# A change to a kernel

A Trainium2 kernel in raw Bass for eight cores. Each change is traced through the code before it is run; then its result is given, and at the end why.

## The inputs

From the reference program:

~~~python
D_MODEL = 1024
BATCH = 1
SEQ = 512
DEPTH = 2
N_HEADS = 16
D_NOPE = 64
D_V = 64
D_CQ = 256
D_CKV = 128
IDX_HEADS = 8
IDX_DIM = 64
TOPK_MAX = 256
Q_BLOCK = 128
W_IN_COLS = D_CQ + D_CKV + IDX_DIM + IDX_HEADS
CONV_WIDTH = 31
D_FF = 4 * D_MODEL
NUM_BUCKETS = 32
MAX_EXACT = 16
MAX_DISTANCE = 128
EPS = 1e-6
N_ATTN_LAYERS = (DEPTH + 1) // 2
N_CONV_LAYERS = DEPTH // 2
kernel_name = "dsa_conformer_interleaved_hybrid"
_drawn_inputs = setup_inputs
def setup_inputs(seed: int = 0) -> dict:
    key = jax.random.key(seed)
    ks = iter(jax.random.split(key, 32))
    nrm = lambda shape, scale: jax.random.normal(next(ks), shape, jnp.float32) * scale
    gain = lambda shape: 1.0 + 0.05 * jax.random.normal(next(ks), shape, jnp.float32)
    nA, nB, D = N_ATTN_LAYERS, N_CONV_LAYERS, D_MODEL
    return {
        "x": nrm((BATCH, SEQ, D), 1.0),
        "norm_mix": gain((DEPTH, D)),
        "norm_mlp": gain((DEPTH, D)),
        "norm_final": gain((D,)),
        "rel_bias": nrm((NUM_BUCKETS, N_HEADS), 0.5),
        "attn_w_in": nrm((nA, D, W_IN_COLS), D ** -0.5),
        "attn_q_norm": gain((nA, D_CQ)),
        "attn_kv_norm": gain((nA, D_CKV)),
        "attn_kidx_norm": gain((nA, IDX_DIM)),
        "attn_w_qidx": nrm((nA, D_CQ, IDX_HEADS * IDX_DIM), D_CQ ** -0.5),
        "attn_w_uq": nrm((nA, D_CQ, N_HEADS * D_NOPE), D_CQ ** -0.5),
        "attn_w_uk": nrm((nA, D_CKV, N_HEADS, D_NOPE), D_CKV ** -0.5),
        "attn_w_uv": nrm((nA, D_CKV, N_HEADS, D_V), D_CKV ** -0.5),
        "attn_w_o": nrm((nA, N_HEADS * D_V, D), (N_HEADS * D_V) ** -0.5),
        "conv_w_pw1": nrm((nB, D, 2 * D), D ** -0.5),
        "conv_b_pw1": nrm((nB, 2 * D), 0.02),
        "conv_w_dw": nrm((nB, CONV_WIDTH, D), CONV_WIDTH ** -0.5),
        "conv_b_dw": nrm((nB, D), 0.02),
        "conv_ln_g": gain((nB, D)),
        "conv_ln_b": nrm((nB, D), 0.02),
        "conv_w_pw2": nrm((nB, D, D), D ** -0.5),
        "conv_b_pw2": nrm((nB, D), 0.02),
        "mlp_w_up": nrm((DEPTH, D, D_FF), D ** -0.5),
        "mlp_w_down": nrm((DEPTH, D_FF, D), D_FF ** -0.5),
    }
def setup_inputs(seed=0):
    import zlib
    import numpy as np
    out = dict(_drawn_inputs(seed))
    spreads = {}
    factors = {'attn_kv_norm': 3.133,
     'conv_b_pw1': 6.557,
     'conv_b_dw': 3.889,
     'conv_ln_b': 7.811,
     'conv_b_pw2': 4.455,
     'conv_ln_g': 3.833}
    for name, (base, spread) in spreads.items():
        noise = np.random.default_rng([zlib.crc32(name.encode()), seed]).standard_normal(out[name].shape)
        drawn = base * np.exp(spread * noise) if base else spread * noise
        out[name] = __import__('jax').numpy.asarray(drawn.astype(out[name].dtype))
    for name, factor in factors.items():
        out[name] = (out[name] * factor).astype(out[name].dtype)
    return out
~~~

## The kernel

This version passes the check below. Parts that the changes do not touch are left out, as marked.

~~~python
from contextlib import ExitStack
import concourse.bass as bass
from concourse import mybir
from concourse.alu_op_type import AluOpType as ALU
F32 = mybir.dt.float32
ACT = mybir.ActivationFunctionType
AXIS = mybir.AxisListType
CORES = 8
P = 128
SEQ, D, D_FF = 512, 1024, 4096
KT = D // P
HEADS, D_HEAD = 16, 64
# ... lines 13 to 19 stand in the diff
EPS = 1e-6
MASKED, NOT_YET, TAKEN = -1e30, -3e38, -3.4e38
OWN = SEQ // CORES
HALO = 32
ROWS = OWN + HALO
KB = SEQ // P
NEAR = SEQ - ROWS - MAX_DISTANCE
BAND = SEQ - NEAR
REV = ROWS - 1 + BAND
X_PARTS = ((0, 1), (1, 2), (2, 4), (4, 6), (6, 7), (7, 8))
X_PART = tuple(i for i, (first, end) in enumerate(X_PARTS) for _ in range(first, end))
# ... lines 31 to 38 left out
RING, EARLY = 18, 10
def mlp_chunk(layer, kind, j):
    first = (C_MLP0, C_MLP1)[layer]
    if kind == "up":
        return first + (4 * j if j < 2 else 8 * j - 8)
    return first + min(8 * j + 12, 8 * GROUPS - 4 * (GROUPS - j))
V_MIX0, V_MLP0, V_MIX1, V_MLP1, V_QN, V_BDW, V_LNG, V_LNB, V_DW = 0, 8, 16, 24, 32, 34, 42, 50, 58
# ... lines 46 to 60 stand in the diff
    with ctx:
        def sb(name, shape, dt=F32):
            return ctx.enter_context(nc.sbuf_tensor(name, shape, dt))
        def sem(name):
            return ctx.enter_context(nc.semaphore(name))
        ring = sb("ring", [P, RING, CHUNK])
        attn_b = sb("attn_b", [P, 4096])
# ... lines 68 to 74 stand in the diff
        ps = ctx.enter_context(nc.psum_tensor("ps", [P, 8, 512], F32))
        def tiles(ap, n):
            return ap.rearrange("p (k n) -> p k n", n=n)
        attn_a = ring[:, EARLY:RING, :].rearrange("p c n -> p (c n)")
        band = tiles(attn_a[0:ROWS, 0:HEADS * BAND], BAND)
# ... lines 80 to 95 stand in the diff
        caus = sc[0:ROWS, 4608:5120]
        rows_rsum = tiles(sc[:, 512:704], ROWS)
        sqk, ssum = tiles(sc[:, 0:1024], SEQ), sc[:, 1024:1536]
        junk = sc[:, 2304:3328]
        relb, onehot, revs = sc[0:NB, 3328:3344], sc[0:NB, 3344:3344 + REV], sc[0:HEADS, 3840:3840 + REV]
# ... lines 101 to 108 left out
        uT, conv, dev, dsq = tiles(sc[:, 4096:4864], ROWS), sc[:, 0:512], sc[:, 512:1024], sc[:, 1024:1536]
        act_taps, tap_sums, products = ([t[:, 512 * i:512 * i + 512].rearrange("p (m j n) -> p m j n", m=2, n=OWN) for i in r]
                                        for t, r in ((attn_b, range(ACT_PLACES)), (attn_b, range(ACT_PLACES, ACT_PLACES + 2)),
                                                     (sa, range(2))))
        z, sz, squares = sc[:, 2560:3072], sc[:, 3072:3584], sc[:, 2560:3584]
# ... lines 114 to 121 stand in the diff
        rsum = tiles(sc[0:ROWS, 704:960], P)
        ms, rr = [small[0:ROWS, 120 + i:121 + i] for i in range(4)], [small[0:ROWS, 124 + i:125 + i] for i in range(4)]
# ... lines 124 to 144 stand in the diff
                "halo_mm", "chain", "glu_mm", "glu_own_rdy", "glu_halo_rdy", "gate_rdy", "u_rdy", "ut_mm", "tap", "mean_mm",
                "dev_rdy", "dsq_rdy", "var_mm", "z_rdy", "silu_rdy", "table_rdy", "act_taps_rdy",
                "conv_rdy", "val_mm", "val_rdy", "inv_rdy", "root_rdy", "ones_rdy", "y_rdy", "nfin_in",
                "batch_summed", "parts_rdy", "pick_rdy", "pick_mm", "rr2_rdy"))
        x_in = [sem(f"x_in{i}") for i in range(len(X_PARTS))]
        ring_in = [sem(f"ring_in{i}") for i in range(RING)]
        def col(v, k=0):
            return vec[:, v + k:v + k + 1]
# ... lines 153 to 165 left out
        def slot_free(sp, c):
            if c >= RING:
                sp.wait_ge(used, c - RING + 1)
            elif c >= EARLY + 6:
                sp.wait_ge(pv_mm, HEADS // 2)
# ... lines 171 to 189 stand in the diff
            sp.dma_start(rev_dram.ap(), revs).then_inc(rev_out, 16)
            sp.wait_ge(rev_out, 16)
            skewed = bass.AP(tensor=rev_dram, offset=0, ap=[[1, ROWS], [REV, HEADS], [1, BAND]])
            sp.dma_start(band[:, :, :], skewed).then_inc(band_in, 16)
            for c in range(CHUNKS):
                slot_free(sp, c)
                sp.dma_start(at(c), weights[c]).then_inc(ring_in[c % RING], 16)
                if c == C_MLP0 + 12:
                    sp.wait_ge(x_rdy, 2)
                    sp.dma_start(bp2, b_pw2).then_inc(bias_in, 16)
                    sp.dma_start(nfin, norm_final.to_broadcast([OWN, D])).then_inc(nfin_in, 16)
            sp.wait_ge(y_rdy, 2)
            sp.dma_start(out, y).then_inc(out_done, 16)
            sp.wait_ge(out_done, 16)
        @block.gpsimd
        def _(pool):
            pool.memset(ident[:, :], 0.0).then_inc(const_rdy, 1)
            pool.memset(ones[:, :], 1.0).then_inc(const_rdy, 1)
            pool.wait_ge(const_rdy, 2)
            pool.affine_select(out=ident[:, :], in_=ident[:, :], compare_op=ALU.not_equal, fill=1.0, base=0,
                               pattern=[[-1, P]], channel_multiplier=1).then_inc(const_rdy, 1)
            for k in range(KT):
                pool.wait_ge(sqk_rdy, k + 1)
                if k == 0:
                    pool.tensor_scalar(ssum, sqk[:, 0, :], 1.0, 1.0, ALU.mult, ALU.mult).then_inc(ssum_add, 1)
# ... lines 215 to 220 stand in the diff
                pool.tensor_tensor(lg[:, h, NEAR:SEQ], lg[:, h, NEAR:SEQ], band[:, h, :], ALU.add).then_inc(bias_added, 1)
        @block.scalar
        def _(act):
            roots = [0]
            def square_root(dst, src):
                roots[0] += 1
                act.wait_ge(inv_rdy, roots[0])
                act.activation(dst, src, ACT.Sqrt).then_inc(root_rdy, 1)
            act.dma_start(gain[:, :], first_gain).then_inc(gain_in, 16)
            act.dma_start(relb, rel_bias).then_inc(rel_in, 16)
            act.dma_start(onehot, buckets).then_inc(rel_in, 16)
            def load_table(function):
                tables[0] += 1
                act.activation(small[:, 231:232], ones[:, 0:1], function).then_inc(table_rdy, 1)
# ... lines 235 to 296 stand in the diff
                    act.activation(lg[:, t, :], lg[:, t, :], ACT.Exp, bias=nmax[:, t:t + 1],
                                   accum_out=sums[:, t:t + 1]).then_inc(ex_rdy, 1)
                h = t - 2
                if h >= 0:
# ... lines 301 to 303 left out
                    act.activation(pT[:, h % 4, :], ps[:, h % 2, 0:KB * ROWS], ACT.Copy).then_inc(pt_rdy, 1)
            def norm_stat(n, rows):
                act.wait_ge(x_rdy, 2 * n + 2)
                act.activation(squares[0:rows, :] if n else junk[0:rows, :], x[0:rows, :], ACT.Square, scale=D ** -0.5,
                               accum_out=ms[n][0:rows, :]).then_inc(ss_rdy, 1)
# ... lines 309 to 354 left out
            def multiply_taps(g, number):
# ... lines 356 to 358 left out
                for m in range(2):
                    for j in range(BATCH):
                        i = BATCH * number + j
                        last = act.activation(act_taps[batch % ACT_PLACES][:, m, j, :], uT[:, 2 * g + m, i:i + OWN], ACT.Identity,
                                              scale=col(V_DW, TAPS * (2 * g + m) + i), bias=0.0 if i else col(V_BDW, 2 * g + m))
# ... lines 364 to 388 left out
            for half in range(2):
                t = slice(512 * half, 512 * half + 512)
                act.wait_ge(x_rdy, 7 + half)
                act.activation(last_squares[:, half, :], x[0:OWN, t], ACT.Square, scale=D ** -0.5,
                               accum_out=ms3[half]).then_inc(ss_rdy, 1)
            square_root(root10[0:OWN, 0:1], inv10[0:OWN, 0:1])
            act.wait_ge(rr_rdy, 5)
            act.activation(y[:, 512:1024], y[:, 512:1024], ACT.Copy, scale=rr[3][0:OWN, :]).then_inc(y_rdy, 1)
        @block.vector
        def _(dve):
            links = [0]
            def link(ins):
                links[0] += 1
                ins.then_inc(chain, 1)
                dve.wait_ge(chain, links[0])
            roots = [0]
            def inverse_root(dst, v, i, y, t):
                roots[0] += 1
                dve.reciprocal(i, v).then_inc(inv_rdy, 1)
                dve.wait_ge(root_rdy, roots[0])
                link(dve.tensor_tensor(t, y, y, ALU.mult))
                link(dve.tensor_tensor(t, t, v, ALU.mult))
                link(dve.tensor_scalar(t, t, -0.5, 1.5, ALU.mult, ALU.add))
                return dve.tensor_tensor(dst, y, t, ALU.mult)
            def row_inverse_root(dst, mean_square, rows):
# ... lines 414 to 422 stand in the diff
                pick_rdy, 1)
            dve.tensor_copy(tiles(pick[OWN:ROWS, :], HALO),
# ... lines 425 to 470 stand in the diff
                dve.match_replace(score, m8, score, TAKEN).then_inc(taken, 1)
                dve.wait_ge(taken, 2 * r + 2)
            dve.tensor_scalar(score, score, TAKEN, MASKED, ALU.not_equal, ALU.mult).then_inc(mask_rdy, 1)
            dve.wait_ge(mask_rdy, 1)
            dve.tensor_tensor(score, score, caus, ALU.add).then_inc(mask_rdy, 1)
            dve.wait_ge(mask_rdy, 2)
            for t in range(HEADS + 4):
                if t < HEADS:
# ... lines 479 to 482 left out
                    dve.tensor_scalar(nmax[:, t:t + 1], rmax[:, t:t + 1], -1.0, None, ALU.mult).then_inc(nm_rdy, 1)
# ... lines 484 to 558 left out
            def multiply(g, number):
                dst = products[number % 2] if number else tap_sums[g % 2]
                i = VECTOR_BATCHES[number]
                dve.tensor_tensor(dst[:, :, 0:min(BATCH, TAPS - i), :], *windows(g, i), ALU.mult).then_inc(tap, 1)
            def add(g, number, after):
# ... lines 564 to 622 left out
            for half in range(2):
                t = slice(512 * half, 512 * half + 512)
                dve.scalar_tensor_tensor(x[0:OWN, t], own_half(half), rr[2][0:OWN, :], x[0:OWN, t], ALU.mult,
                                         ALU.add).then_inc(x_rdy, 1)
            dve.wait_ge(nfin_in, 16)
            for half in range(2):
                t = slice(512 * half, 512 * half + 512)
                dve.wait_ge(x_rdy, 7 + half)
                last = dve.tensor_tensor(y[:, t], x[0:OWN, t], nfin[:, t], ALU.mult)
# ... lines 632 to 636 left out
            dve.tensor_scalar(y[:, 0:512], y[:, 0:512], rr[3][0:OWN, :], None, ALU.mult).then_inc(y_rdy, 1)
        @block.tensor
        def _(pe):
            def keep_clock(pause, bank):
                for _ in range(PAUSES[pause]):
# ... lines 642 to 678 stand in the diff
                                         stop=k == 1)
# ... lines 680 to 726 stand in the diff
            def values(pair):
                pe.wait_ge(pt_rdy, 2 * pair + 2)
                if pair >= 2:
                    pe.wait_ge(o_rdy, pair - 1)
# ... lines 731 to 737 left out
            def inverse_sums(pair):
# ... lines 739 to 741 left out
                pe.transpose(ps[:, 4 + pair % 2, 0:ROWS], rsum[:, pair % 2, :], ident[0:ROWS, 0:ROWS]).then_inc(ot_mm, 1)
# ... lines 743 to 753 left out
            def out_rows(pair, rows):
                w, first, last = tiles(at(C_WO + pair // 2), D)[:, pair % 2, :], pair == 0, pair == KT - 1
# ... lines 756 to 831 left out
            def mlp(layer):
# ... lines 833 to 853 left out
                def own_side(j, f):
                    first = P * (f % 4) + OWN * (f // 4)
                    return hid_own[j % 2][:, first:first + OWN]
                def halo_side(j, f):
                    first = P * (f % 2) + HALO * (f // 2)
# ... lines 859 to 908 left out
            def by_channel(g):
# ... lines 910 to 913 left out
                dst = values_and_gates(g)
# ... lines 915 to 969 left out
def kernel(**inputs):
# ... lines 971 to 976 left out
    def by_partition(w):
        return _np.ascontiguousarray(w.reshape(-1, P, w.shape[-1]).transpose(1, 0, 2))
# ... lines 979 to 993 left out
    def cols(v):
        return v.reshape(-1, P).T
    w_in = a["attn_w_in"][0]
    c_q, c_kv, k_idx, w_idx = _np.split(w_in, [D_CQ, D_CQ + D_CKV, D_CQ + D_CKV + IDX_DIM], axis=1)
    vectors = [cols(a["norm_mix"][0]), cols(a["norm_mlp"][0]), cols(a["norm_mix"][1]), cols(a["norm_mlp"][1]),
# ... lines 999 to 1002 left out
    near = NB // 2
    large = near + (_np.log(_np.maximum(dist, 1).astype(_np.float32) / near) / _np.float32(_math.log(MAX_DISTANCE / near))
                    * (NB - near)).astype(_np.int32)
    bucket = _np.where(dist < near, dist, _np.minimum(large, NB - 1))
# ... lines 1007 to 1019 stand in the diff
    for core in range(CORES):
        newest = OWN * core + OWN - 1
        keys = _np.zeros((SEQ, D), _np.float32)
        keys[SEQ - 1 - newest:] = xs[:newest + 1]
        own = _np.ascontiguousarray(keys[::-1][:ROWS])
# ... lines 1025 to 1035 stand in the diff
    program(nc, *args)
    r = _run(nc, maps, core_ids=list(range(CORES)))
    return _np.concatenate([r.results[c]["out"][::-1] for c in range(CORES)])[None]
~~~

## The check

Each version is built for the chip and then run in the instruction-level simulator with its race detector on. The run must end, and the outputs must be finite and agree with the reference within bounds. A version can fail by a data race, a semaphore race, a deadlock, NaN or inf, wrong values, a read of memory that it has not written, or a refusal by the build. The simulator fills memory that was never written with NaN and refuses most reads of bytes that still belong to an earlier tile.

## Change 1, to the kernel above

~~~diff
--- before.py
+++ after.py
@@ -13,7 +13,9 @@
 D_CQ, D_CKV = 256, 128
 IDX_HEADS, IDX_DIM = 8, 64
 W_IN = D_CQ + D_CKV + IDX_DIM + IDX_HEADS
-KV_COLS, OWN_COLS = D_CKV + IDX_DIM, D_CQ + IDX_HEADS
+KW_COLS = IDX_DIM + IDX_HEADS
+Q_COLS = KW_COLS + D_CQ
+G_QN, G_KIN, G_COLS = KT, KT + 2, KT + 3
 TOPK = min(256, SEQ // 4)
 NB, MAX_DISTANCE = 32, 128
 TAPS = 31
@@ -46,15 +48,17 @@
 V_KVN = V_DW + KT * TAPS
 V_KIN, V_PW1 = V_KVN + 1, V_KVN + 2
 V_HALO, V_ALL = V_PW1 + 2 * KT, V_PW1 + 2 * KT + 1
+SCORE_BANKS, LATENT_BANKS = (6, 7, 0, 1), (1, 0, 4, 3)
+VALUE_ORDER = tuple((kb, part) for part in range(2) for kb in range(KB))
 UNITS, BATCH, ACT_BATCHES, ACT_PLACES = 4, 4, 3, 6
 ACT_TAPS = BATCH * ACT_BATCHES
 VECTOR_BATCHES = tuple(range(ACT_TAPS, TAPS, BATCH))
 V_STEPS = 2 * len(VECTOR_BATCHES) - 1
 HALF = KT // 2
-PAUSES = {"first inputs": 8, "projection norms": 9, "key latents": 4, "index queries": 2, "exponentials": 8,
+PAUSES = {"first inputs": 8, "exponentials": 8,
           "first probabilities": 3, "deviations": 5, "gated rows": 14, "second pointwise sums": 8,
           "attention's sums": 6, "first MLP's sums": 4}
-def program(nc, keys_t, own_x, causal, first_gain, vectors, w_in, rel_bias, buckets, w_qidx, w_uq, w_uk, w_uv,
+def program(nc, first_in, own_x, causal, first_gain, vectors, rel_bias, buckets, w_qidx, w_uq, w_uk, w_uv,
             b_pw2, norm_final, weights, out):
     rev_dram = nc.dram_tensor("reversed_bias", (HEADS, REV), F32, kind="Internal")
     ctx = ExitStack()
@@ -68,7 +72,7 @@
         sa = sb("sa", [P, 4096])
         sc = sb("sc", [P, 5120])
         x = sb("x", [ROWS, D])
-        vec, gain = sb("vec", [P, V_ALL]), sb("gain", [P, KT])
+        vec, gain = sb("vec", [P, V_ALL]), sb("gain", [P, G_COLS])
         ident = sb("ident", [P, P])
         ones = sb("ones", [P, P])
         pick, small = sb("pick", [ROWS, P]), sb("small", [P, 240])
@@ -80,16 +84,17 @@
         ckv = tiles(attn_a[:, 3584:4096], P)
         lg = tiles(attn_a[0:ROWS, 4096:4096 + HEADS * SEQ], SEQ)
         val = tiles(attn_a[:, 12288:16384], HEADS * D_HEAD)
-        xkT, win = tiles(attn_a[:, 4096:8192], SEQ), tiles(attn_a[:, 8192:8192 + KT * W_IN], W_IN)
+        xin = tiles(attn_a[:, 4096:4096 + KT * (SEQ + W_IN)], SEQ + W_IN)
+        xkT, win = xin[:, :, 0:SEQ], xin[:, :, SEQ:SEQ + W_IN]
         wqidx, wuq = tiles(attn_a[:, 12288:13312], 512), tiles(attn_a[:, 13312:15360], 1024)
-        xoT = tiles(attn_a[:, 15360:15360 + KT * ROWS], ROWS)
         def own_keys(k):
             last = xkT[:, k, SEQ - 1:SEQ]
             return bass.AP(tensor=last.tensor, offset=last.offset, ap=[last.ap[0], [-1, ROWS]])
         wuk, wuv = tiles(attn_b[:, 0:1024], P), attn_b[:, 1024:2048]
         qlT, ckvT = tiles(attn_b[:, 2048:3584], ROWS), attn_b[:, 3584:4096]
         qiT, qhT, cqT = tiles(sa[:, 0:384], ROWS), tiles(sa[:, 384:1152], ROWS), tiles(sa[:, 1152:1344], ROWS)
-        cq, kid, kidT = sa[0:ROWS, 1344:1600], tiles(sa[:, 1600:2112], P), sa[:, 2112:2624]
+        wT, ksq, kidT = sa[IDX_DIM:KW_COLS, 1344:1344 + ROWS], sa[0:IDX_DIM, 1600:2112], sa[:, 2112:2624]
+        cqsq, rdiag, kvsq = sc[:, 1728:1920], tiles(attn_b[:, 2048:2560], P), tiles(attn_b[:, 2560:3072], P)
         relu_s = tiles(sa[0:ROWS, 2624:3648], SEQ)
         score = sc[0:ROWS, 0:512]
         pT, oT = tiles(sc[:, 1536:3072], KB * ROWS), tiles(sc[:, 3840:4608], ROWS)
@@ -114,8 +119,9 @@
         x3g = tiles(sc[:, 1536:2048], OWN)
         last_squares = tiles(sc[0:OWN, 0:1024], 512)
         y = sc[0:OWN, 3584:4608]
-        v5, ms9, v10, r10 = small[:, 0:5], small[:, 5:14], small[:, 14:24], small[:, 24:34]
-        sso = small[0:ROWS, 34:35]
+        ss5, ms5, v5, r5, y5, t5 = (small[:, 5 * i:5 * i + 5] for i in range(6))
+        ksum, v4, r4, y4, t4 = (small[:, 128 + 4 * i:132 + 4 * i] for i in range(5))
+        exponent, v10 = small[:, 32:37], small[:, 148:149]
         wsc = small[0:ROWS, 40:48]
         m8 = small[0:ROWS, 48:56]
         rmax, nmax, sums = (small[0:ROWS, 56 + 16 * i:72 + 16 * i] for i in range(3))
@@ -124,21 +130,23 @@
         ms3 = [small[0:OWN, 222 + i:223 + i] for i in range(2)]
         mean, rr2, rr_parts = small[:, 128:192], small[:, 232:234], small[0:ROWS, 234:236]
         inv, root, step = (sc[:, 1536 + OWN * i:1536 + OWN * i + OWN] for i in range(3))
-        inv10, root10, step10 = (small[:, 192 + 10 * i:202 + 10 * i] for i in range(3))
+        inv10, root10, step10 = (small[:, 192 + i:193 + i] for i in range(3))
         variance, rstd = sc[:, 1728:1792], sc[:, 4608:4672]
-        (vec_in, gain_in, own_rdy, xo_in, rel_in, caus_in, wq_in, wu_in, rev_out, band_in, bias_in, out_done, const_rdy,
-         win_rdy, sqk_rdy, ssum_add, ss_mm, rev_mm, rev_rdy, kv_mm, own_mm, stat_rdy, own_stat, ckv_rdy,
-         kid_rdy, cq_rdy, kT_mm, kT_rdy, cqT_mm, cqT_rdy, qi_mm, qi_rdy, qh_mm, qh_rdy, sc_mm, sc_relu, sc_acc, taken,
+        (vec_in, gain_in, xo_in, rel_in, caus_in, wq_in, wuq_in, wu_in, rev_out, band_in, bias_in, out_done, const_rdy,
+         win_rdy, ckvw_rdy, sqk_rdy, ssum_add, rev_mm, rev_rdy, cq_mm, kid_mm, kid_rdy, wT_rdy, wsc_mm, wsc_rdy, ksq_rdy, ksum_mm,
+         ksum_rdy, step4, r4_rdy, rdiag_rdy, scale_mm, scaled, cqsq_rdy, cqsum_mm, ckv_mm, stat_rdy, step5, r5_rdy, ckv_rdy,
+         kT_mm, kT_rdy, cqT_rdy, qi_mm, qi0_rdy, qi_rdy, qh_mm, qh_rdy, sc_mm, sc_relu, sc_acc, taken,
          mask_rdy, ql_mm, ql_rdy, lg_mm, lg_rdy, bias_added, lgd_rdy, nm_rdy, ex_rdy, rc_rdy, pt_mm, pt_rdy, pv_mm,
          o_rdy, ot_mm, rt_rdy, x_rdy, ss_rdy, rr_rdy, used, xt_mm, xg_rdy, relu_rdy, hid_rdy, ht_mm,
          halo_mm, chain, glu_mm, glu_own_rdy, glu_halo_rdy, gate_rdy, u_rdy, ut_mm, tap, mean_mm, dev_rdy, dsq_rdy,
          var_mm, z_rdy, silu_rdy, table_rdy, act_taps_rdy, conv_rdy, val_mm, val_rdy, inv_rdy, root_rdy,
          ones_rdy, y_rdy, nfin_in, batch_summed, parts_rdy, pick_rdy, pick_mm, rr2_rdy) = (
             sem(name) for name in (
-                "vec_in", "gain_in", "own_rdy", "xo_in", "rel_in", "caus_in", "wq_in", "wu_in", "rev_out", "band_in", "bias_in",
-                "out_done", "const_rdy", "win_rdy", "sqk_rdy", "ssum_add", "ss_mm", "rev_mm", "rev_rdy",
-                "kv_mm", "own_mm", "stat_rdy", "own_stat", "ckv_rdy", "kid_rdy", "cq_rdy", "kT_mm", "kT_rdy",
-                "cqT_mm", "cqT_rdy", "qi_mm", "qi_rdy", "qh_mm", "qh_rdy", "sc_mm", "sc_relu", "sc_acc", "taken",
+                "vec_in", "gain_in", "xo_in", "rel_in", "caus_in", "wq_in", "wuq_in", "wu_in", "rev_out", "band_in", "bias_in",
+                "out_done", "const_rdy", "win_rdy", "ckvw_rdy", "sqk_rdy", "ssum_add", "rev_mm", "rev_rdy", "cq_mm", "kid_mm",
+                "kid_rdy", "wT_rdy", "wsc_mm", "wsc_rdy", "ksq_rdy", "ksum_mm", "ksum_rdy", "step4", "r4_rdy", "rdiag_rdy",
+                "scale_mm", "scaled", "cqsq_rdy", "cqsum_mm", "ckv_mm", "stat_rdy", "step5", "r5_rdy", "ckv_rdy",
+                "kT_mm", "kT_rdy", "cqT_rdy", "qi_mm", "qi0_rdy", "qi_rdy", "qh_mm", "qh_rdy", "sc_mm", "sc_relu", "sc_acc", "taken",
                 "mask_rdy", "ql_mm", "ql_rdy", "lg_mm", "lg_rdy", "bias_added", "lgd_rdy", "nm_rdy", "ex_rdy",
                 "rc_rdy", "pt_mm", "pt_rdy", "pv_mm", "o_rdy", "ot_mm", "rt_rdy", "x_rdy", "ss_rdy", "rr_rdy",
                 "used", "xt_mm", "xg_rdy", "relu_rdy", "hid_rdy", "ht_mm",
@@ -171,19 +179,18 @@
             elif c >= EARLY + 2:
                 sp.wait_ge(pt_mm, 4 * (c - EARLY - 1))
             elif c >= EARLY:
-                sp.wait_ge(kT_mm, 2)
+                sp.wait_ge(kT_mm, 1)
                 sp.wait_ge(bias_added, HEADS)
         block = ctx.enter_context(nc.Block())
         @block.sync
         def _(sp):
             for i, (first, end) in enumerate(X_PARTS):
-                sp.dma_start(xkT[:, first:end, :], keys_t[:, first:end, :]).then_inc(x_in[i], 16)
-                sp.dma_start(win[:, first:end, :], w_in[:, first:end, :]).then_inc(x_in[i], 16)
+                sp.dma_start(xin[:, first:end, :], first_in[:, first:end, :]).then_inc(x_in[i], 16)
+            sp.dma_start(wqidx[:, :, :], w_qidx).then_inc(wq_in, 16)
+            sp.dma_start(wuq[:, :, :], w_uq).then_inc(wuq_in, 16)
             sp.dma_start(vec[:, :], vectors).then_inc(vec_in, 16)
+            sp.dma_start(caus, causal).then_inc(caus_in, 16)
             sp.dma_start(x[:, :], own_x).then_inc(xo_in, 16)
-            sp.dma_start(wqidx[:, :, :], w_qidx).then_inc(wq_in, 16)
-            sp.dma_start(wuq[:, :, :], w_uq).then_inc(wu_in, 16)
-            sp.dma_start(caus, causal).then_inc(caus_in, 16)
             sp.dma_start(wuk[:, :, :], w_uk).then_inc(wu_in, 16)
             sp.dma_start(wuv, w_uv).then_inc(wu_in, 16)
             sp.wait_ge(rev_rdy, 1)
@@ -215,6 +222,30 @@
                 else:
                     pool.wait_ge(ssum_add, k)
                     pool.tensor_tensor(ssum, ssum, sqk[:, k % 2, :], ALU.add).then_inc(ssum_add, 1)
+            def inverse_root(dst, v, y, t, steps):
+                def link(ins):
+                    steps[1] += 1
+                    ins.then_inc(steps[0], 1)
+                    pool.wait_ge(steps[0], steps[1])
+                link(pool.tensor_tensor(y, v, exponent[:, 0:v.shape[1]], ALU.pow))
+                link(pool.tensor_tensor(t, y, y, ALU.mult))
+                link(pool.tensor_tensor(t, t, v, ALU.mult))
+                link(pool.tensor_scalar(t, t, -0.5, 1.5, ALU.mult, ALU.add))
+                return pool.tensor_tensor(dst, y, t, ALU.mult)
+            pool.memset(exponent, -0.5).then_inc(step5, 1)
+            pool.wait_ge(step5, 1)
+            pool.wait_ge(ksum_rdy, 2)
+            pool.tensor_scalar(v4, ss5[:, 0:4], EPS, EPS * EPS, ALU.mult, ALU.add).then_inc(step4, 1)
+            pool.wait_ge(step4, 1)
+            pool.tensor_tensor(v4, v4, ksum, ALU.add).then_inc(step4, 1)
+            pool.wait_ge(step4, 2)
+            inverse_root(r4, v4, y4, t4, [step4, 2]).then_inc(r4_rdy, 1)
+            pool.wait_ge(stat_rdy, KB + 2)
+            pool.tensor_scalar(v5, ss5, EPS, EPS * EPS, ALU.mult, ALU.add).then_inc(step5, 1)
+            pool.wait_ge(step5, 2)
+            pool.tensor_tensor(v5, v5, ms5, ALU.add).then_inc(step5, 1)
+            pool.wait_ge(step5, 3)
+            inverse_root(r5, v5, y5, t5, [step5, 3]).then_inc(r5_rdy, 1)
             pool.wait_ge(band_in, 16)
             for h in range(HEADS):
                 pool.wait_ge(lg_rdy, h + 1)
@@ -235,62 +266,81 @@
                 act.wait_ge(table_rdy, tables[0])
             tables = [0]
             act.wait_ge(const_rdy, 2)
-            load_table(ACT.Sqrt)
+            load_table(ACT.Exp)
             for k in range(KT):
-                act.wait_ge(x_in[X_PART[k]], 32)
+                act.wait_ge(x_in[X_PART[k]], 16)
                 if k >= 2:
                     act.wait_ge(ssum_add, k - 1)
                 act.activation(sqk[:, k % 2, :], xkT[:, k, :], ACT.Square, scale=D ** -0.5).then_inc(sqk_rdy, 1)
-                act.activation(xoT[:, k, :], own_keys(k), ACT.Copy).then_inc(own_rdy, 1)
-            act.wait_ge(xo_in, 16)
-            act.activation(junk[0:ROWS, :], x[:, :], ACT.Square, scale=D ** -0.5, accum_out=sso).then_inc(own_stat, 1)
-            for b in range(KB):
-                act.wait_ge(kv_mm, b + 1)
-                act.activation(sa[:, 2624 + 192 * b:2752 + 192 * b], ps[:, b, 0:D_CKV], ACT.Square, scale=D_CKV ** -0.5,
-                               accum_out=ms9[:, b:b + 1]).then_inc(stat_rdy, 1)
-                act.activation(sa[:, 2752 + 192 * b:2816 + 192 * b], ps[:, b, D_CKV:KV_COLS], ACT.Square, scale=IDX_DIM ** -0.5,
-                               accum_out=ms9[:, 4 + b:5 + b]).then_inc(stat_rdy, 1)
-            act.wait_ge(own_mm, 1)
-            act.wait_ge(ones_rdy, 2)
-            act.activation(sc[0:ROWS, 1728:1984], ps[0:ROWS, 4, 0:D_CQ], ACT.Square, scale=D_CQ ** -0.5,
-                           accum_out=ms9[0:ROWS, 8:9]).then_inc(own_stat, 1)
-            square_root(root10, inv10)
-            act.wait_ge(cq_rdy, 2)
-            for b in range(KB):
-                act.activation(ckv[:, b, :], ps[:, b, 0:D_CKV], ACT.Copy, scale=r10[:, b:b + 1]).then_inc(ckv_rdy, 1)
-            act.wait_ge(kT_mm, 1)
-            act.activation(ckvT, ps[:, 6, :], ACT.Copy, scale=col(V_KVN)).then_inc(kT_rdy, 1)
-            act.wait_ge(qi_mm, 1)
-            act.activation(qiT.rearrange("p k n -> p (k n)"), ps[:, 4, 0:4 * ROWS], ACT.Copy).then_inc(qi_rdy, 1)
-            def queries(n):
-                act.wait_ge(qh_mm, n + 1)
-                act.activation(qhT[:, 4 * n:4 * n + 4, :].rearrange("p k n -> p (k n)"), ps[:, 1 + n, 0:4 * ROWS], ACT.Copy,
-                               scale=D_HEAD ** -0.5).then_inc(qh_rdy, 1)
+            act.wait_ge(gain_in, 16)
+            act.wait_ge(cq_mm, 1)
+            for n in range(2):
+                act.activation(cqT[:, n, :], ps[:, 2 + n, 0:ROWS], ACT.Copy, scale=gain[:, G_QN + n:G_QN + n + 1]).then_inc(
+                    cqT_rdy, 1)
+            act.wait_ge(kid_mm, 2)
+            for half in range(2):
+                act.activation(kidT[IDX_DIM * half:IDX_DIM * half + IDX_DIM, 256:512], ps[0:IDX_DIM, 1, 0:256], ACT.Copy).then_inc(
+                    kid_rdy, 1)
+            newest = ps[IDX_DIM:KW_COLS, 1, 255:256]
+            act.activation(wT, bass.AP(tensor=newest.tensor, offset=newest.offset, ap=[newest.ap[0], [-1, ROWS]]), ACT.Copy).then_inc(
+                wT_rdy, 1)
+            act.wait_ge(qi_mm, 2)
+            act.activation(qiT[:, 1:4, :].rearrange("p k n -> p (k n)"), ps[:, 4, 0:3 * ROWS], ACT.Copy,
+                           scale=gain[:, G_KIN:G_KIN + 1]).then_inc(qi_rdy, 1)
+            act.wait_ge(kid_rdy, 4)
+            act.activation(ksq, kidT[0:IDX_DIM, :], ACT.Square, scale=IDX_DIM ** -0.5).then_inc(ksq_rdy, 1)
             for h in range(IDX_HEADS):
                 act.wait_ge(sc_mm, h + 1)
                 if h >= 2:
                     act.wait_ge(sc_acc, h - 1)
-                act.activation(relu_s[:, h % 2, :], ps[0:ROWS, 3 + h % 2, :], ACT.Relu).then_inc(sc_relu, 1)
+                act.activation(relu_s[:, h % 2, :], ps[0:ROWS, SCORE_BANKS[h % 4], :], ACT.Relu).then_inc(sc_relu, 1)
+                if h == 1:
+                    act.wait_ge(ksum_mm, 1)
+                    act.activation(ss5[:, 0:4], ps[:, 2, 208:212], ACT.Copy).then_inc(ksum_rdy, 1)
+                    act.activation(ksum, ps[:, 2, 212:216], ACT.Copy).then_inc(ksum_rdy, 1)
+                if h == 4:
+                    act.wait_ge(r4_rdy, 1)
+                    for b in range(KB):
+                        act.activation(rdiag[:, b, :], ident[:, :], ACT.Copy, scale=r4[:, b:b + 1]).then_inc(rdiag_rdy, 1)
+            act.activation(tiles(cqsq, ROWS), ps[:, 2:4, 0:ROWS], ACT.Square, scale=D_CQ ** -0.5).then_inc(cqsq_rdy, 1)
+            act.wait_ge(ones_rdy, 2)
+            act.wait_ge(xo_in, 16)
+            act.activation(junk[0:ROWS, :], x[:, :], ACT.Square, scale=D ** -0.5, accum_out=ss5[0:ROWS, 4:5]).then_inc(stat_rdy, 1)
+            act.wait_ge(cqsum_mm, 1)
+            act.activation(ms5[0:ROWS, 4:5], ps[0:ROWS, 2, 216:217], ACT.Copy).then_inc(stat_rdy, 1)
+            act.wait_ge(ckv_mm, 1)
+            for b in range(KB):
+                act.activation(kvsq[:, b, :], ps[:, 5, P * b:P * b + P], ACT.Square, scale=D_CKV ** -0.5,
+                               accum_out=ms5[:, b:b + 1]).then_inc(stat_rdy, 1)
+            def queries(n):
+                act.wait_ge(qh_mm, n + 1)
+                act.activation(qhT[:, 4 * n:4 * n + 4, :].rearrange("p k n -> p (k n)"), ps[:, 4 - n, 0:4 * ROWS], ACT.Copy,
+                               scale=D_HEAD ** -0.5).then_inc(qh_rdy, 1)
             queries(0)
             queries(1)
-            def take_values(*parts):
-                for n in parts:
-                    act.wait_ge(val_mm, n + 1)
-                    act.activation(val[:, n // 2, 512 * (n % 2):512 * (n % 2) + 512], ps[:, 3 - n % 2, :],
-                                   ACT.Copy).then_inc(val_rdy, 1)
-            take_values(0, 1)
             latents = qlT.rearrange("p (g m e) n -> p g e m n", m=4, e=2)
+            act.wait_ge(r5_rdy, 1)
+            for b in range(KB):
+                act.activation(ckv[:, b, :], ps[:, 5, P * b:P * b + P], ACT.Copy, scale=r5[:, b:b + 1]).then_inc(ckv_rdy, 1)
             for n in range(4):
                 act.wait_ge(ql_mm, n + 1)
-                act.activation(latents[:, n % 2, n // 2], tiles(ps[:, (1, 4, 5, 0)[n], 0:4 * ROWS], ROWS),
+                act.activation(latents[:, n % 2, n // 2], tiles(ps[:, LATENT_BANKS[n], 0:4 * ROWS], ROWS),
                                ACT.Copy).then_inc(ql_rdy, 1)
-            take_values(2, 3)
-            load_table(ACT.Exp)
+            act.wait_ge(kT_mm, 1)
+            act.wait_ge(vec_in, 16)
+            act.activation(ckvT, ps[:, 7, :], ACT.Copy, scale=col(V_KVN)).then_inc(kT_rdy, 1)
+            def take_values(first):
+                for i in range(first, first + KB):
+                    kb, part = VALUE_ORDER[i]
+                    act.wait_ge(val_mm, i + 1)
+                    act.activation(val[:, kb, 512 * part:512 * part + 512], ps[:, 2 + i % 2, :], ACT.Copy).then_inc(val_rdy, 1)
             for h in range(HEADS):
+                if h == HEADS // 2:
+                    take_values(0)
                 if h == HEADS - 4:
-                    take_values(*range(4, 2 * KB))
+                    take_values(KB)
                 act.wait_ge(lg_mm, h + 1)
-                act.activation(lg[:, h, :], ps[0:ROWS, 6 + h % 2, :], ACT.Copy).then_inc(lg_rdy, 1)
+                act.activation(lg[:, h, :], ps[0:ROWS, 6 + h % 2, :], ACT.Copy, scale=r5[0:ROWS, 4:5]).then_inc(lg_rdy, 1)
             for t in range(HEADS + 2):
                 if t < HEADS:
                     act.wait_ge(nm_rdy, t + 1)
@@ -414,9 +464,8 @@
                 v = v10[0:rows, 0:1]
                 link(dve.tensor_scalar(v, mean_square, EPS, None, ALU.add))
                 return inverse_root(dst, v, inv10[0:rows, 0:1], root10[0:rows, 0:1], step10[0:rows, 0:1])
-            dve.memset(v10[:, 9:10], 1.0).then_inc(ones_rdy, 1)
-            dve.memset(ms9[:, 8:9], 1.0).then_inc(ones_rdy, 1)
-            dve.memset(v5[:, 4:5], 1.0).then_inc(ones_rdy, 1)
+            dve.memset(ss5[:, 4:5], 1.0).then_inc(ones_rdy, 1)
+            dve.memset(ms5[:, 4:5], 1.0).then_inc(ones_rdy, 1)
             dve.memset(rr_parts, 0.0).then_inc(parts_rdy, 1)
             dve.wait_ge(const_rdy, 3)
             dve.tensor_copy(tiles(pick[0:OWN, :], OWN), ident[0:OWN, 0:OWN].unsqueeze(1).to_broadcast([OWN, 2, OWN])).then_inc(
@@ -425,46 +474,35 @@
                             ident[OWN:ROWS, OWN:ROWS].unsqueeze(1).to_broadcast([HALO, 4, HALO])).then_inc(pick_rdy, 1)
             dve.wait_ge(gain_in, 16)
             for k in range(KT):
-                dve.wait_ge(x_in[X_PART[k]], 32)
-                dve.tensor_scalar(win[:, k, :], win[:, k, :], gain[:, k:k + 1], None, ALU.mult).then_inc(win_rdy, 1)
-            dve.wait_ge(own_stat, 1)
-            dve.wait_ge(ones_rdy, 3)
-            dve.tensor_scalar(v10[0:ROWS, 9:10], sso, EPS, None, ALU.add)
-            dve.tensor_scalar(v5[0:ROWS, 4:5], sso, EPS, None, ALU.add)
-            dve.wait_ge(ss_mm, 1)
-            link(dve.tensor_scalar(v5[:, 0:4], ps[:, 5, 0:4], EPS, None, ALU.add))
-            dve.wait_ge(stat_rdy, 2 * KB)
-            dve.wait_ge(own_stat, 2)
-            for t, v in ((slice(0, 4), slice(0, 4)), (slice(4, 9), slice(0, 5))):
-                last = dve.scalar_tensor_tensor(v10[:, t], v5[:, v], EPS, ms9[:, t], ALU.mult, ALU.add)
-            link(last)
-            link(inverse_root(r10, v10, inv10, root10, step10))
-            own_scaled = [dve.tensor_scalar(cq, ps[0:ROWS, 4, 0:D_CQ], r10[0:ROWS, 8:9], None, ALU.mult),
-                          dve.tensor_scalar(wsc, ps[0:ROWS, 4, D_CQ:OWN_COLS], r10[0:ROWS, 9:10], (IDX_HEADS * IDX_DIM) ** -0.5,
-                                            ALU.mult, ALU.mult)]
-            for ins in own_scaled:
-                ins.then_inc(cq_rdy, 1)
-            dve.wait_ge(rev_mm, 1)
-            dve.tensor_copy(revs, ps[0:HEADS, 7, 0:REV]).then_inc(rev_rdy, 1)
-            dve.wait_ge(cqT_mm, 1)
-            for n in range(2):
-                dve.tensor_scalar(cqT[:, n, :], ps[:, 5, 128 * n:128 * n + ROWS], col(V_QN, n), None, ALU.mult).then_inc(
-                    cqT_rdy, 1)
-            for b in range(KB):
-                dve.wait_ge(ckv_rdy, b + 1)
-                dve.tensor_scalar(tiles(kid[:, b, :], IDX_DIM), ps[:, b, D_CKV:KV_COLS].unsqueeze(1).to_broadcast([P, 2, IDX_DIM]),
-                                  r10[:, 4 + b:5 + b], None, ALU.mult).then_inc(kid_rdy, 1)
-            dve.wait_ge(kT_mm, 2)
-            dve.tensor_scalar(kidT, ps[:, 7, :], col(V_KIN), None, ALU.mult).then_inc(kT_rdy, 1)
-            dve.wait_ge(caus_in, 16)
-            dve.wait_ge(cq_rdy, 2)
+                dve.wait_ge(x_in[X_PART[k]], 16)
+                for part, done in ((slice(0, Q_COLS), win_rdy), (slice(Q_COLS, W_IN), ckvw_rdy)):
+                    dve.tensor_scalar(win[:, k, part], win[:, k, part], gain[:, k:k + 1], None, ALU.mult).then_inc(done, 1)
+                if k == 1:
+                    dve.wait_ge(rev_mm, 1)
+                    dve.tensor_copy(revs, ps[0:HEADS, 7, 0:REV]).then_inc(rev_rdy, 1)
+            dve.wait_ge(kid_mm, 1)
+            for half in range(2):
+                dve.tensor_copy(kidT[IDX_DIM * half:IDX_DIM * half + IDX_DIM, 0:256], ps[0:IDX_DIM, 0, 0:256]).then_inc(kid_rdy, 1)
+            dve.wait_ge(qi_mm, 1)
+            dve.tensor_scalar(qiT[:, 0, :], ps[:, 5, 0:ROWS], gain[:, G_KIN:G_KIN + 1], None, ALU.mult).then_inc(qi0_rdy, 1)
+            dve.wait_ge(wsc_mm, 1)
+            dve.tensor_scalar(wsc, ps[0:ROWS, 2, 200:208], (IDX_HEADS * IDX_DIM) ** -0.5, None, ALU.mult).then_inc(wsc_rdy, 1)
+            dve.wait_ge(wsc_rdy, 1)
             for h in range(IDX_HEADS):
                 dve.wait_ge(sc_relu, h + 1)
-                if h:
+                if h == 0:
+                    ins = dve.tensor_scalar(score, relu_s[:, 0, :], wsc[:, 0:1], None, ALU.mult)
+                else:
                     dve.wait_ge(sc_acc, h)
-                dve.scalar_tensor_tensor(score, relu_s[:, h % 2, :], wsc[:, h:h + 1], score if h else caus, ALU.mult,
-                                         ALU.add).then_inc(sc_acc, 1)
+                    ins = dve.scalar_tensor_tensor(score, relu_s[:, h % 2, :], wsc[:, h:h + 1], score, ALU.mult, ALU.add)
+                ins.then_inc(sc_acc, 1)
+            dve.wait_ge(scale_mm, 1)
             dve.wait_ge(sc_acc, IDX_HEADS)
+            dve.tensor_tensor(score, score, ps[0:ROWS, 6, :], ALU.mult).then_inc(scaled, 1)
+            dve.wait_ge(caus_in, 16)
+            dve.wait_ge(scaled, 1)
+            dve.tensor_tensor(score, score, caus, ALU.add).then_inc(scaled, 1)
+            dve.wait_ge(scaled, 2)
             for r in range(TOPK // 8):
                 dve.max(m8, score).then_inc(taken, 1)
                 dve.wait_ge(taken, 2 * r + 1)
@@ -642,37 +680,26 @@
                     pe.matmul(ps[:, bank, 0:P], ones[:, :], ones[:, :], start=True, stop=True)
             pe.wait_ge(const_rdy, 3)
             keep_clock("first inputs", 6)
-            for k in range(KT + 1):
-                if k < KT:
-                    pe.wait_ge(win_rdy, k + 1)
-                    for b in range(KB):
-                        last = pe.matmul(ps[:, b, 0:KV_COLS], xkT[:, k, P * b:P * b + P], win[:, k, 0:KV_COLS], start=k == 0,
-                                         stop=k == KT - 1)
-                        if k == KT - 1:
-                            last.then_inc(kv_mm, 1)
-                if k:
-                    pe.wait_ge(own_rdy, k)
-                    last = pe.matmul(ps[0:ROWS, 4, 0:OWN_COLS], xoT[:, k - 1, :], win[:, k - 1, KV_COLS:W_IN], start=k == 1,
-                                     stop=k == KT)
-            last.then_inc(own_mm, 1)
-            pe.wait_ge(rel_in, 32)
-            pe.matmul(ps[0:HEADS, 7, 0:REV], relb, onehot, start=True, stop=True).then_inc(rev_mm, 1)
-            pe.wait_ge(ssum_add, KT)
-            for b in range(KB):
-                last = pe.matmul(ps[:, 5, b:b + 1], ssum[:, P * b:P * b + P], ones[:, 0:1], start=True, stop=True)
-            last.then_inc(ss_mm, 1)
-            keep_clock("projection norms", 6)
-            pe.wait_ge(cq_rdy, 2)
-            for n in range(2):
-                last = pe.transpose(ps[:, 5, 128 * n:128 * n + ROWS], cq[:, 128 * n:128 * n + 128], ident[0:ROWS, 0:ROWS])
-            last.then_inc(cqT_mm, 1)
-            keep_clock("key latents", 6)
-            pe.wait_ge(ckv_rdy, KB)
-            for b in range(KB):
-                last = pe.transpose(ps[:, 6, P * b:P * b + P], ckv[:, b, :], ident[:, :])
-            last.then_inc(kT_mm, 1)
-            def feature_tiles(bank, w, first):
-                for t in range(4):
+            def latent_keys(b, k):
+                return pe.matmul(ps[:, 5, P * b:P * b + P], xkT[:, k, P * b:P * b + P], win[:, k, Q_COLS:W_IN], start=k == 0,
+                                 stop=k == KT - 1)
+            for k in range(KT):
+                pe.wait_ge(win_rdy, k + 1)
+                for n in range(2):
+                    last = pe.matmul(ps[:, 2 + n, 0:ROWS], win[:, k, KW_COLS + P * n:KW_COLS + P * n + P],
+                                     own_keys(k), start=k == 0, stop=k == KT - 1)
+                if k == KT - 1:
+                    last.then_inc(cq_mm, 1)
+                for half in range(2):
+                    last = pe.matmul(ps[0:KW_COLS, half, 0:256], win[:, k, 0:KW_COLS], xkT[:, k, 256 * half:256 * half + 256],
+                                     start=k == 0, stop=k == KT - 1)
+                    if k == KT - 1:
+                        last.then_inc(kid_mm, 1)
+                if k == 0:
+                    pe.wait_ge(rel_in, 32)
+                    pe.matmul(ps[0:HEADS, 7, 0:REV], relb, onehot, start=True, stop=True).then_inc(rev_mm, 1)
+            def feature_tiles(bank, w, first, n):
+                for t in range(n):
                     f = slice(P * (first + t), P * (first + t) + P)
                     for k in range(2):
                         last = pe.matmul(ps[:, bank, ROWS * t:ROWS * t + ROWS], w[:, k, f], cqT[:, k, :], start=k == 0,
@@ -680,47 +707,77 @@
                 return last
             pe.wait_ge(wq_in, 16)
             pe.wait_ge(cqT_rdy, 2)
-            feature_tiles(4, wqidx, 0).then_inc(qi_mm, 1)
+            feature_tiles(5, wqidx, 0, 1).then_inc(qi_mm, 1)
+            feature_tiles(4, wqidx, 1, 3).then_inc(qi_mm, 1)
+            pe.wait_ge(wT_rdy, 1)
+            pe.transpose(ps[0:ROWS, 2, 200:208], wT, ident[IDX_DIM:KW_COLS, IDX_DIM:KW_COLS]).then_inc(wsc_mm, 1)
+            pe.wait_ge(kid_rdy, 4)
+            for h in range(IDX_HEADS):
+                half = slice(IDX_DIM * (h % 2), IDX_DIM * (h % 2) + IDX_DIM)
+                if h == 0:
+                    pe.wait_ge(qi0_rdy, 1)
+                if h == 2:
+                    pe.wait_ge(qi_rdy, 1)
+                if h >= 4:
+                    pe.wait_ge(sc_relu, h - 3)
+                pe.matmul(ps[0:ROWS, SCORE_BANKS[h % 4], :], qiT[half, h // 2, :], kidT[half, :], start=True, stop=True).then_inc(
+                    sc_mm, 1)
+                if h == 3:
+                    pe.wait_ge(ksq_rdy, 1)
+                    pe.wait_ge(ssum_add, KT)
+                    pe.wait_ge(wsc_rdy, 1)
+                    for b in range(KB):
+                        pe.matmul(ps[:, 2, 208 + b:209 + b], ssum[:, P * b:P * b + P], ones[:, 0:1], start=True, stop=True)
+                        last = pe.matmul(ps[:, 2, 212 + b:213 + b], ksq[:, P * b:P * b + P], ones[0:IDX_DIM, 0:1], start=True,
+                                         stop=True)
+                    last.then_inc(ksum_mm, 1)
+            pe.wait_ge(ckvw_rdy, KT)
             pe.wait_ge(rev_rdy, 1)
-            pe.wait_ge(kid_rdy, KB)
             for b in range(KB):
-                last = pe.transpose(ps[:, 7, P * b:P * b + P], kid[:, b, :], ident[:, :])
-            last.then_inc(kT_mm, 1)
-            pe.wait_ge(qi_rdy, 1)
-            keep_clock("index queries", 0)
-            pe.wait_ge(kT_rdy, 2)
-            for h in range(IDX_HEADS):
-                half = slice(64 * (h % 2), 64 * (h % 2) + 64)
-                if h >= 2:
-                    pe.wait_ge(sc_relu, h - 1)
-                pe.matmul(ps[0:ROWS, 3 + h % 2, :], qiT[half, h // 2, :], kidT[half, :], start=True, stop=True).then_inc(
-                    sc_mm, 1)
-            pe.wait_ge(wu_in, 48)
-            feature_tiles(1, wuq, 0).then_inc(qh_mm, 1)
-            feature_tiles(2, wuq, 4).then_inc(qh_mm, 1)
-            def key_values(*parts):
-                for n in parts:
-                    if n == 0:
-                        pe.wait_ge(sc_relu, IDX_HEADS)
-                    elif n == 1:
-                        pe.wait_ge(qh_rdy, 2)
-                    else:
-                        pe.wait_ge(val_rdy, n - 1)
-                    pe.matmul(ps[:, 3 - n % 2, :], ckvT[:, P * (n // 2):P * (n // 2) + P],
-                              wuv[:, 512 * (n % 2):512 * (n % 2) + 512], start=True, stop=True).then_inc(val_mm, 1)
-            key_values(0, 1)
+                for k in range(KT):
+                    last = latent_keys(b, k)
+                if b == 0:
+                    pe.wait_ge(sc_relu, 5)
+                    for part in range(KB):
+                        pe.wait_ge(rdiag_rdy, part + 1)
+                        r = pe.matmul(ps[0:ROWS, 6, P * part:P * part + P], ones[:, 0:ROWS], rdiag[:, part, :], start=True, stop=True)
+                    r.then_inc(scale_mm, 1)
+            last.then_inc(ckv_mm, 1)
+            pe.wait_ge(cqsq_rdy, 1)
+            for n in range(2):
+                last = pe.matmul(ps[0:ROWS, 2, 216:217], cqsq[:, ROWS * n:ROWS * n + ROWS], ones[:, 0:1], start=n == 0, stop=n == 1)
+            last.then_inc(cqsum_mm, 1)
+            pe.wait_ge(wuq_in, 16)
+            feature_tiles(4, wuq, 0, 4).then_inc(qh_mm, 1)
+            pe.wait_ge(sc_relu, IDX_HEADS)
+            feature_tiles(3, wuq, 4, 4).then_inc(qh_mm, 1)
+            pe.wait_ge(wu_in, 32)
             pe.wait_ge(qh_rdy, 2)
             for n in range(4):
                 half = slice(64 * (n // 2), 64 * (n // 2) + 64)
                 for t in range(4):
-                    last = pe.matmul(ps[:, (1, 4, 5, 0)[n], ROWS * t:ROWS * t + ROWS], wuk[half, 4 * (n % 2) + t, :],
+                    last = pe.matmul(ps[:, LATENT_BANKS[n], ROWS * t:ROWS * t + ROWS], wuk[half, 4 * (n % 2) + t, :],
                                      qhT[half, 4 * (n % 2) + t, :], start=True, stop=True)
                 last.then_inc(ql_mm, 1)
-            key_values(2, 3)
+            pe.wait_ge(ckv_rdy, KB)
+            for b in range(KB):
+                last = pe.transpose(ps[:, 7, P * b:P * b + P], ckv[:, b, :], ident[:, :])
+            last.then_inc(kT_mm, 1)
+            def key_values(first):
+                for i in range(first, first + KB):
+                    kb, part = VALUE_ORDER[i]
+                    if i >= 2:
+                        pe.wait_ge(val_rdy, i - 1)
+                    pe.matmul(ps[:, 2 + i % 2, :], ckvT[:, P * kb:P * kb + P], wuv[:, 512 * part:512 * part + 512], start=True,
+                              stop=True).then_inc(val_mm, 1)
+            pe.wait_ge(kT_rdy, 1)
             pe.wait_ge(ql_rdy, 4)
+            pe.wait_ge(scaled, 1)
             for h in range(HEADS):
+                if h == HEADS // 2:
+                    key_values(0)
                 if h == HEADS - 4:
-                    key_values(*range(4, 2 * KB))
+                    key_values(KB)
                 if h >= 2:
                     pe.wait_ge(lg_rdy, h - 1)
                 pe.matmul(ps[0:ROWS, 6 + h % 2, :], qlT[:, h, :], ckvT, start=True, stop=True).then_inc(lg_mm, 1)
@@ -1007,13 +1064,14 @@
     buckets = (bucket[None, :] == _np.arange(NB)[:, None]).astype(_np.float32)
     buckets[NB - 1] -= 1.0
     shared = {
-        "first_gain": cols(a["norm_mix"][0]).copy(),
-        "w_in": by_partition(_np.concatenate([c_kv, k_idx, c_q, w_idx], axis=1)),
+        "first_gain": _np.ascontiguousarray(_np.concatenate(
+            [cols(a["norm_mix"][0]), cols(a["attn_q_norm"][0]), _np.concatenate([a["attn_kidx_norm"][0]] * 2)[:, None]], axis=1)),
         "rel_bias": _np.ascontiguousarray(a["rel_bias"]), "buckets": buckets,
         "w_qidx": by_partition(a["attn_w_qidx"][0]), "w_uq": by_partition(a["attn_w_uq"][0]),
         "w_uk": by_partition(a["attn_w_uk"][0].transpose(1, 2, 0).reshape(HEADS * D_HEAD, D_CKV)),
         "w_uv": _np.ascontiguousarray(a["attn_w_uv"][0].reshape(D_CKV, HEADS * D_HEAD)),
         "b_pw2": _np.ascontiguousarray(a["conv_b_pw2"]), "norm_final": a["norm_final"].reshape(1, D), "weights": weights}
+    first_weights = by_partition(_np.concatenate([k_idx, w_idx, c_q, c_kv], axis=1))
     xs = a["x"][0]
     rows, slots = _np.arange(ROWS), _np.arange(SEQ)
     maps = []
@@ -1025,11 +1083,11 @@
         token = newest - SEQ + 1 + slots
         visible = (slots[None, :] <= SEQ - 1 - rows[:, None]) & (token[None, :] >= 0)
         halo = _np.full((P, 1), 1.0 if core else 0.0, _np.float32)
-        maps.append({"keys_t": by_partition(keys.T), "own_x": own,
+        maps.append({"first_in": _np.ascontiguousarray(_np.concatenate([by_partition(keys.T), first_weights], axis=2)), "own_x": own,
                      "causal": _np.where(visible, 0.0, NOT_YET).astype(_np.float32),
                      "vectors": _np.ascontiguousarray(_np.concatenate(vectors + [halo], axis=1)), **shared})
     nc = _bacc.Bacc("TRN2", target_bir_lowering=False, num_devices=1)
-    names = ("keys_t", "own_x", "causal", "first_gain", "vectors", "w_in", "rel_bias", "buckets", "w_qidx", "w_uq",
+    names = ("first_in", "own_x", "causal", "first_gain", "vectors", "rel_bias", "buckets", "w_qidx", "w_uq",
              "w_uk", "w_uv", "b_pw2", "norm_final", "weights")
     args = [nc.dram_tensor(n, maps[0][n].shape, _mybir.dt.float32, kind="ExternalInput").ap() for n in names]
     args.append(nc.dram_tensor("out", (OWN, D), _mybir.dt.float32, kind="ExternalOutput").ap())
~~~

### Trace

1. Hunks in order.
   - Constants: columns become k_idx, w_idx, c_q, c_kv (KW_COLS 72, Q_COLS 328); SCORE_BANKS and LATENT_BANKS are added.
   - Layout: `xin` (SEQ + W_IN = 968 columns by 8) replaces xkT, win and xoT; `wT`, `ksq`, `cqsq`, `rdiag`, `kvsq` are new, and `small` is re-cut.
   - Semaphores: own_rdy, ss_mm, kv_mm, own_mm, own_stat, cq_rdy and cqT_mm go; ksum_mm, scaled, r4_rdy, r5_rdy and others come.
   - SP: one DMA per X_PART; wuq gets its own semaphore.
   - GpSimd: two inverse roots through `pow`.
   - ScalarE, VectorE, TensorE: the projection, index scores, scaling, latents and values are rewritten.
   - Host: weights are reordered and packed in `first_in`.

2. Layout sums. `xin` covers attn_a 4096 to 4096 + 8·968 = 11840, below `wqidx` at 12288. In `sa`: cqT ends at 1344, wT 1344:1440, ksq 1600:2112, kidT 2112:2624, relu_s from 2624. In `small`: ss5..t5 fill 0:30, exponent 32:37, wsc 40:48, ksum..t4 128:148, v10 148, inv10.. 192:195. These are disjoint among the live ones.

3. DMA counts. Each `x_in[i]` now receives one 16, and both readers wait 16. `wu_in` receives 32 from wuk and wuv, and `pe.wait_ge(wu_in, 32)` matches. `wuq_in` has one DMA and a wait for 16.

4. Algebra. Raw k divided by sqrt(ksum + EPS·(ss+EPS)) equals the normed key, which is what `v4` builds from `EPS, EPS * EPS` plus ksum. The row factor of the query is positive, so relu and the top-k order tolerate its absence. The kidx gain moves onto qiT, stacked twice for 128 partitions. A zero padding key gives v4 = 1e-12 and a root of 1e6, times a zero score: finite. `lg` takes the row scale r5[:, 4:5] in the evacuation. The values are consistent.

5. wT: column 255 of bank 1 is key 511, stepping back 96 columns to 160. Partitions 64:72 are w_idx. The transpose uses `ident[IDX_DIM:KW_COLS, IDX_DIM:KW_COLS]`, an 8×8 identity on the same partitions. Legal.

6. Bank 2 holds cq in 0:96, wsc in 200:208, sums in 208:217. Do the later `start=True` writes destroy cq? The Trainium skill's PSUM page says only the bits of the bank are cleared, not the data, and cq has finished accumulating at cq_mm. Conflicts: the transpose follows `cqT_rdy` 2 and `wT_rdy`; the ksum matmuls follow `wsc_rdy`; cqsum follows `cqsq_rdy`. ACT reads 208:216 only after ksum_mm. Ordered.

7. Score banks 6, 7, 0, 1. Bank 7 held the reversed bias; `pe.wait_ge(rev_rdy, 1)` now stands after the scores. VectorE copies revs at k == 1, before its scaling of k = 2, and TensorE waits win_rdy 3 and more, then qi0_rdy; VectorE's FIFO carries this. Banks 0 and 1 are guarded by `kid_rdy` 4 and `wT_rdy`. For h = 4..7, `sc_relu, h - 3` guards reuse. Bank 6 for the scale waits sc_relu 5; lg in bank 6 waits `scaled` 1.

8. Banks 5, 4, 3. The latent keys follow qi0_rdy (bank 5). wuq tiles in bank 4 follow qi_rdy; in bank 3 they follow cqsq_rdy. The latents in (1, 0, 4, 3) follow sc_relu 8 and qh_rdy 2. Values in banks 2 and 3 follow ql_rdy 4. No conflict appears.

9. GpSimd steps. step5: the memset gives 1, v5 gives 2, the add 3, links 4 to 7. step4: 1, 2, links 3 to 6. Counts match the waits. `stat_rdy, KB + 2` = 6: one junk, one ms5 copy, four kvsq. rdiag (attn_b 2048:2560) is read by TensorE before ql_mm, which gates the ACT writes of qlT there. Whether GpSimd takes `ALU.pow` is something the Trainium skill does not say; nothing printed refuses it.

10. Removed waits. Before, VectorE waited `ss_mm`, which TensorE raised only after `pe.wait_ge(ssum_add, KT)`. So all of Pool's additions were done before VectorE touched `score`. Does something still order that? `score = sc[0:ROWS, 0:512]`, and `sqk = tiles(sc[:, 0:1024], SEQ)` makes sqk[:, 0, :] the same bytes, sc columns 0:512.

11. The last users of sqk place 0: ACT writes it at k = 6 after `ssum_add` 5; Pool reads it at k = 6 in `pool.tensor_tensor(ssum, ssum, sqk[:, k % 2, :], ALU.add)`, which raises ssum_add to 7. ACT's last wait, at k = 7, is `ssum_add, k - 1` = 6, so only Pool's k = 0..5 are covered. Pool's k = 6 read is covered by no ACT wait on `ssum_add`.

12. The first new writer is VectorE's h = 0: `ins = dve.tensor_scalar(score, relu_s[:, 0, :], wsc[:, 0:1], None, ALU.mult)`. Its waits back: `sc_relu` 1 from ACT, from `sc_mm` 1; `wsc_rdy` and `wsc_mm` 1; kid_mm, qi_mm, and earlier const_rdy, gain_in, x_in, rev_mm. TensorE before h = 0 waits const_rdy, win_rdy 8, rel_in, wq_in, cqT_rdy, wT_rdy, kid_rdy 4, qi0_rdy. ACT before its relu h = 0 waits const_rdy, table_rdy, x_in, ssum_add up to 6, gain_in, cq_mm, kid_mm, qi_mm, kid_rdy, sc_mm 1. None of these descends from ssum_add 7.

13. Is there a later line that closes it? TensorE's `pe.wait_ge(ssum_add, KT)` stands inside `if h == 3`, after the matmul of h = 3 is issued. ACT's ksum_mm wait stands at h == 1 after relu 1 has been signalled, so VectorE's writes for h = 0 and h = 1 need neither. Pool's remaining semaphores for other engines (r4_rdy, r5_rdy, bias_added) come later still. const_rdy comes earlier. The architecture page makes the engines independent streams synchronised only by semaphores, so the pair, Pool read and VectorE write of sc[0:96, 0:512], is unordered.

14. Remaining places. Pool's ssum at 1024:1536 and cqsq at 1728:1920 do not meet score. junk at 2304:3328 is ACT's own. No cycle shows: Pool's r4 needs ksum_rdy at ACT h = 1, which needs TensorE h = 3, which needs only scores without reuse waits; rdiag at ACT h = 4 then follows. No deadlock.

15. Weighing: values, banks, counts and legality hold. The one fault is the lost order between Pool's k = 6 addition and the first score write. In time Pool probably finishes earlier, so values would survive, but a detector that looks for ordering should report it. The forecast is a data race on SBUF, with doubt remaining about how the detector treats a pair far apart in time.

Verdict before the run: it fails with a data race (chance of passing: 20 in 100).

### Result

The version failed with a data race.

~~~text
RaceCondition: Single-core race (core 0)
WRITE(sc) without proper synchronization with prior op READ(sc) which is Pool instruction #15, but this WRITE is only synchronized with Pool instructions through #14.
Prior Instruction I-254 :  PL TensorTensor wait:S[ssum_add]>=6 out=[dt.float32@sc_set+1024:[[5120, 128], [1, 512]]] in=[dt.float32@sc_set+1024:[[5120, 128], [1, 512]], dt.float32@sc_set:[[5120, 128], [1, 512]]] op=AluOpType.add  update:S[ssum_add]++1
Current Instruction I-822 : DVE TensorScalarPtr wait:S[sc_relu]>=1 out=[dt.float32@sc_set:[[5120, 96], [1, 512]]] in=[dt.float32@sa_set+2624:[[4096, 96], [1, 512]], dt.float32@small_set+40:[[240, 96], [1, 1]]] op0=AluOpType.mult reverse0=False op1=AluOpType.bypass reverse1=False apply_transpose=False is_tensor_scalar_addr=False is_scalar_tensor_tensor=False is_tensor_tensor_scan=False negate_second_output=False  update:S[sc_acc]++1
~~~

## Trying a fix

Steps 10 to 13 found this. I-254, which waits for `ssum_add` 6, is the k = 6 addition, Pool instruction #15; I-822 is the h = 0 write of `score`. VectorE needs the removed order back: `ssum_add` at `KT` before its first score write.

~~~diff
--- before.py
+++ after.py
@@ -489,4 +489,5 @@
             dve.tensor_scalar(wsc, ps[0:ROWS, 2, 200:208], (IDX_HEADS * IDX_DIM) ** -0.5, None, ALU.mult).then_inc(wsc_rdy, 1)
             dve.wait_ge(wsc_rdy, 1)
+            dve.wait_ge(ssum_add, KT)
             for h in range(IDX_HEADS):
                 dve.wait_ge(sc_relu, h + 1)
~~~

`ssum_add` reaches exactly 8, so the wait covers the k = 6 read of sc 0:512 and the k = 7 read of sc 512:1024, before every later VectorE write there. Pool's additions need only ScalarE's squares and its own earlier sums, and those squares need only inputs and earlier additions, so no cycle arises. The remaining risk is a second race or wrong values that the first report hid; the layouts and counts printed show none. Chance of passing: 85 in 100.

The patched version passed the check.

The run confirms that the patched version passes; it was not run on a chip. The patch cures the fault. A count of 7 would cover the read of `score`'s columns; 8 also covers the k = 7 read, so VectorE's weighting of the scores can no longer overlap Pool's last addition. The forecast's "those squares need only inputs and earlier additions" is false: ScalarE first waits for `const_rdy` 2 and `table_rdy`, neither closing a cycle.

## Why change 1 failed

The deciding rule is the message's, and the Trainium skill's architecture overview agrees: engines synchronise only through semaphores, so a write over old contents must be ordered after their last read. In the kernel before the change, VectorE waited for `ss_mm`, raised after `ssum_add` reached KT, before it wrote `score`.

On a chip the pair is likewise unordered; a late Pool read would take scores into `ssum`. Pool likely finishes first, so harm depends on timing; not run.

The trace in hindsight. The forecast was right. Steps 10 to 13 decided it, and the message names that very pair.

Step 14 is false where TensorE's h = 3 sums need "only scores without reuse waits": the code also waits there for `ksq_rdy` 1, `ssum_add` KT and `wsc_rdy` 1. All three come from earlier instructions that do not need `ksum_rdy`, so its finding of no cycle holds.

The patched version passed the build and the simulator, which settles there the doubt over `ALU.pow` in step 9 and bears out the findings on banks, values and deadlock. The remark in step 15 that Pool "probably finishes earlier" is a guess, not run.

To carry over. When a change removes a cross-engine wait, list each buffer whose bytes the waiting engine, or an engine that waits on it, later reads or overwrites. Check that the remaining waits reach the last write before each such read, and the last read and write of the old contents before each overwrite, not merely the last but one.
